# Filler matmuls that keep the tensor engine busy at the end of routing and the start of the expert phase, and a separate PSUM home for the last tile's ranks

A Trainium2 kernel in raw Bass, reviewed for correctness before it was run.

## The reference

~~~python
import math
import jax, jax.numpy as jnp
from jax import lax
import numpy as np
D_MODEL = 1024
BATCH = 1
SEQ = 1024
DEPTH = 1
DEC_BATCH = 1
DEC_SEQ = 32
PAST_LEN = 2048
CHUNK = 64
Q_BLOCK = 128
EPS = 1e-6
SB_HEADS = 8
SB_DIM = 64
SB_W = SB_HEADS * SB_DIM
MLA_HEADS = 8
MLA_NOPE = 64
MLA_ROPE = 32
MLA_V = 64
Q_RANK = 384
KV_RANK = 256
ROPE_THETA = 10000.0
MLA_W = MLA_HEADS * MLA_V
MIX_W = SB_W + MLA_W
SPLITS = (SB_W, 2 * SB_W, 3 * SB_W, 3 * SB_W + Q_RANK, 3 * SB_W + Q_RANK + KV_RANK)
IN_COLS = 3 * SB_W + Q_RANK + KV_RANK + MLA_ROPE
N_GROUPS = 4
EXP_PER_GROUP = 8
N_EXPERTS = N_GROUPS * EXP_PER_GROUP
TOP_K = 2
D_EXPERT = 256
kernel_name = 'streaming_hybrid_sb_mla_hmoe'
def rmsnorm(x, g):
    xf = x.astype(jnp.float32)
    y = xf * lax.rsqrt(jnp.mean(xf * xf, axis=-1, keepdims=True) + EPS)
    return (y * g.astype(jnp.float32)).astype(x.dtype)
def modulate(h, shift, scale):
    return h * (1 + scale[:, None, :]) + shift[:, None, :]
def rope_tables(pos):
    inv = ROPE_THETA ** (-jnp.arange(0, MLA_ROPE, 2, dtype=jnp.float32) / MLA_ROPE)
    ang = pos.astype(jnp.float32)[:, None] * inv[None, :]
    return jnp.cos(ang), jnp.sin(ang)
def rope(x, cos, sin):
    x1, x2 = jnp.split(x, 2, axis=-1)
    cos = cos.astype(x.dtype)
    sin = sin.astype(x.dtype)
    return jnp.concatenate([x1 * cos - x2 * sin, x1 * sin + x2 * cos], axis=-1)
def sb_attend(q, k, v, q_pos, k_pos):
    z = jnp.einsum('bqhd,bkhd->bhqk', q, k, preferred_element_type=jnp.float32) / math.sqrt(SB_DIM)
    allowed = k_pos[None, :] < q_pos[:, None]
    log_beta = jax.nn.log_sigmoid(z)
    log_1m = jnp.where(allowed, jax.nn.log_sigmoid(-z), 0.0)
    suffix = lax.cumsum(log_1m, axis=z.ndim - 1, reverse=True) - log_1m
    w = jnp.where(allowed, jnp.exp(log_beta + suffix), 0.0)
    return jnp.einsum('bhqk,bkhd->bqhd', w.astype(v.dtype), v)
def mla_attend(q, k, v, q_pos, k_pos):
    z = jnp.einsum('bqhd,bkhd->bhqk', q, k, preferred_element_type=jnp.float32) / math.sqrt(MLA_NOPE + MLA_ROPE)
    allowed = (k_pos // CHUNK)[None, :] <= (q_pos // CHUNK)[:, None]
    p = jax.nn.softmax(jnp.where(allowed, z, -1e30), axis=-1)
    return jnp.einsum('bhqk,bkhd->bqhd', p.astype(v.dtype), v)
def query_blocks(fn, q_sb, q_mla, pos):
    B, S = q_sb.shape[:2]
    if S <= Q_BLOCK:
        return fn(q_sb, q_mla, pos)
    nb = S // Q_BLOCK
    def split(a):
        return a.reshape(B, nb, Q_BLOCK, *a.shape[2:]).swapaxes(0, 1)
    out = lax.map(lambda args: fn(*args), (split(q_sb), split(q_mla), pos.reshape(nb, Q_BLOCK)))
    return out.swapaxes(0, 1).reshape(B, S, out.shape[-1])
def hier_moe(h, w_rg, b_rg, w_re, b_re, w_gate, w_up, w_down):
    def per_seq(hs):
        g_logits = jnp.dot(hs, w_rg, preferred_element_type=jnp.float32) + b_rg.astype(jnp.float32)
        g_prob = jax.nn.softmax(g_logits, axis=-1)
        g_sel = jnp.argmax(g_logits, axis=-1)
        p_g = jnp.take_along_axis(g_prob, g_sel[:, None], axis=-1)
        e_logits = jnp.dot(hs, w_re, preferred_element_type=jnp.float32) + b_re.astype(jnp.float32)
        e_logits = e_logits.reshape(hs.shape[0], N_GROUPS, EXP_PER_GROUP)
        e_in = jnp.take_along_axis(e_logits, g_sel[:, None, None], axis=1)[:, 0]
        top_v, top_i = lax.top_k(e_in, TOP_K)
        w2 = jax.nn.softmax(top_v, axis=-1) * p_g
        idx = g_sel[:, None] * EXP_PER_GROUP + top_i
        gates = jnp.einsum('ske,sk->se', jax.nn.one_hot(idx, N_EXPERTS, dtype=jnp.float32), w2)
        a = jnp.einsum('sd,edf->sef', hs, w_gate)
        b = jnp.einsum('sd,edf->sef', hs, w_up)
        act = jax.nn.silu(a) * b * gates[:, :, None].astype(a.dtype)
        return jnp.einsum('sef,efd->sd', act, w_down)
    return lax.map(per_seq, h)
def trunk_layer(x, c, pos, past, w):
    (w_ada, b_ada, g_mix, w_in, g_sb_q, g_sb_k, g_qa, w_qb, g_kva, w_kvb,
     g_mq_nope, g_mk_nope, g_mq_pe, g_mk_pe, w_out, g_ffn,
     w_rg, b_rg, w_re, b_re, w_gate, w_up, w_down) = w
    B, S, _ = x.shape
    mod = jnp.dot(jax.nn.silu(c), w_ada) + b_ada
    sh_a, sc_a, gt_a, sh_m, sc_m, gt_m = jnp.split(mod, 6, axis=-1)
    h = modulate(rmsnorm(x, g_mix), sh_a, sc_a)
    u = jnp.dot(h, w_in)
    q_sb, k_sb, v_sb, q_lat, kv_lat, kpe_raw = jnp.split(u, SPLITS, axis=-1)
    cos, sin = rope_tables(pos)
    q_sb = rmsnorm(q_sb.reshape(B, S, SB_HEADS, SB_DIM), g_sb_q)
    k_sb_new = rmsnorm(k_sb.reshape(B, S, SB_HEADS, SB_DIM), g_sb_k)
    v_sb_new = v_sb.reshape(B, S, SB_HEADS, SB_DIM)
    qm = jnp.dot(rmsnorm(q_lat, g_qa), w_qb).reshape(B, S, MLA_HEADS, MLA_NOPE + MLA_ROPE)
    q_nope = rmsnorm(qm[..., :MLA_NOPE], g_mq_nope)
    q_pe = rope(rmsnorm(qm[..., MLA_NOPE:], g_mq_pe), cos[:, None, :], sin[:, None, :])
    q_mla = jnp.concatenate([q_nope, q_pe], axis=-1)
    ckv_new = rmsnorm(kv_lat, g_kva)
    kpe_new = rope(rmsnorm(kpe_raw, g_mk_pe), cos, sin)
    if past is None:
        k_sb_all, v_sb_all, ckv_all, kpe_all = k_sb_new, v_sb_new, ckv_new, kpe_new
        k_pos = pos
    else:
        pk, pv, pc, pp = past
        k_sb_all = jnp.concatenate([pk, k_sb_new], axis=1)
        v_sb_all = jnp.concatenate([pv, v_sb_new], axis=1)
        ckv_all = jnp.concatenate([pc, ckv_new], axis=1)
        kpe_all = jnp.concatenate([pp, kpe_new], axis=1)
        k_pos = jnp.arange(pk.shape[1] + S, dtype=jnp.int32)
    T = ckv_all.shape[1]
    kv = jnp.dot(ckv_all, w_kvb).reshape(B, T, MLA_HEADS, MLA_NOPE + MLA_V)
    k_nope = rmsnorm(kv[..., :MLA_NOPE], g_mk_nope)
    v_mla = kv[..., MLA_NOPE:]
    k_mla = jnp.concatenate([k_nope, jnp.broadcast_to(kpe_all[:, :, None, :], (B, T, MLA_HEADS, MLA_ROPE))], axis=-1)
    def attend(qs_sb, qs_mla, qp):
        o_sb = sb_attend(qs_sb, k_sb_all, v_sb_all, qp, k_pos)
        o_mla = mla_attend(qs_mla, k_mla, v_mla, qp, k_pos)
        tq = qs_sb.shape[1]
        return jnp.concatenate([o_sb.reshape(B, tq, SB_W), o_mla.reshape(B, tq, MLA_W)], axis=-1)
    o = query_blocks(attend, q_sb, q_mla, pos)
    x = x + gt_a[:, None, :] * jnp.dot(o, w_out)
    h2 = modulate(rmsnorm(x, g_ffn), sh_m, sc_m)
    x = x + gt_m[:, None, :] * hier_moe(h2, w_rg, b_rg, w_re, b_re, w_gate, w_up, w_down)
    return x, (k_sb_new, v_sb_new, ckv_new, kpe_new)
def setup_inputs(seed: int = 0) -> dict:
    key = jax.random.key(seed)
    ks = iter(jax.random.split(key, 48))
    f32 = jnp.float32
    def nrm(shape, scale=1.0):
        return jax.random.normal(next(ks), shape, f32) * scale
    def gain(n):
        return 1.0 + nrm((DEPTH, n), 0.05)
    D = D_MODEL
    return {
        'x_prompt': nrm((BATCH, SEQ, D)),
        'x_sample': nrm((DEC_BATCH, DEC_SEQ, D)),
        'cache_sb_k': nrm((DEPTH, DEC_BATCH, PAST_LEN, SB_HEADS, SB_DIM)),
        'cache_sb_v': nrm((DEPTH, DEC_BATCH, PAST_LEN, SB_HEADS, SB_DIM)),
        'cache_mla_ckv': nrm((DEPTH, DEC_BATCH, PAST_LEN, KV_RANK)),
        'cache_mla_kpe': nrm((DEPTH, DEC_BATCH, PAST_LEN, MLA_ROPE)),
        'c_prompt': nrm((BATCH, D)),
        'c_sample': nrm((DEC_BATCH, D)),
        'w_ada': nrm((DEPTH, D, 6 * D), 0.5 * D ** -0.5),
        'b_ada': nrm((DEPTH, 6 * D), 0.02),
        'g_mix': gain(D),
        'w_in': nrm((DEPTH, D, IN_COLS), D ** -0.5),
        'g_sb_q': gain(SB_DIM),
        'g_sb_k': gain(SB_DIM),
        'g_qa': gain(Q_RANK),
        'w_qb': nrm((DEPTH, Q_RANK, MLA_HEADS * (MLA_NOPE + MLA_ROPE)), Q_RANK ** -0.5),
        'g_kva': gain(KV_RANK),
        'w_kvb': nrm((DEPTH, KV_RANK, MLA_HEADS * (MLA_NOPE + MLA_V)), KV_RANK ** -0.5),
        'g_mq_nope': gain(MLA_NOPE),
        'g_mk_nope': gain(MLA_NOPE),
        'g_mq_pe': gain(MLA_ROPE),
        'g_mk_pe': gain(MLA_ROPE),
        'w_out': nrm((DEPTH, MIX_W, D), MIX_W ** -0.5),
        'g_ffn': gain(D),
        'w_rg': nrm((DEPTH, D, N_GROUPS), D ** -0.5),
        'b_rg': nrm((DEPTH, N_GROUPS), 0.01),
        'w_re': nrm((DEPTH, D, N_EXPERTS), D ** -0.5),
        'b_re': nrm((DEPTH, N_EXPERTS), 0.01),
        'w_gate': nrm((DEPTH, N_EXPERTS, D, D_EXPERT), D ** -0.5),
        'w_up': nrm((DEPTH, N_EXPERTS, D, D_EXPERT), D ** -0.5),
        'w_down': nrm((DEPTH, N_EXPERTS, D_EXPERT, D), D_EXPERT ** -0.5),
    }
def reference(x_prompt, x_sample, cache_sb_k, cache_sb_v, cache_mla_ckv, cache_mla_kpe,
              c_prompt, c_sample, w_ada, b_ada, g_mix, w_in, g_sb_q, g_sb_k, g_qa, w_qb,
              g_kva, w_kvb, g_mq_nope, g_mk_nope, g_mq_pe, g_mk_pe, w_out, g_ffn,
              w_rg, b_rg, w_re, b_re, w_gate, w_up, w_down):
    weights = (w_ada, b_ada, g_mix, w_in, g_sb_q, g_sb_k, g_qa, w_qb, g_kva, w_kvb,
               g_mq_nope, g_mk_nope, g_mq_pe, g_mk_pe, w_out, g_ffn,
               w_rg, b_rg, w_re, b_re, w_gate, w_up, w_down)
    pos_p = jnp.arange(x_prompt.shape[1], dtype=jnp.int32)
    pos_s = cache_sb_k.shape[2] + jnp.arange(x_sample.shape[1], dtype=jnp.int32)
    yp, ys = x_prompt, x_sample
    st_p, st_s = [], []
    for l in range(DEPTH):
        wl = tuple(wt[l] for wt in weights)
        yp, sp = trunk_layer(yp, c_prompt, pos_p, None, wl)
        ys, ss = trunk_layer(ys, c_sample, pos_s,
                             (cache_sb_k[l], cache_sb_v[l], cache_mla_ckv[l], cache_mla_kpe[l]), wl)
        st_p.append(sp)
        st_s.append(ss)
    sb_k_prompt = jnp.stack([s[0] for s in st_p])
    sb_v_prompt = jnp.stack([s[1] for s in st_p])
    ckv_prompt = jnp.stack([s[2] for s in st_p])
    kpe_prompt = jnp.stack([s[3] for s in st_p])
    sb_k_sample = jnp.stack([s[0] for s in st_s])
    sb_v_sample = jnp.stack([s[1] for s in st_s])
    ckv_sample = jnp.stack([s[2] for s in st_s])
    kpe_sample = jnp.stack([s[3] for s in st_s])
    return (yp, ys, sb_k_prompt, sb_v_prompt, ckv_prompt, kpe_prompt,
            sb_k_sample, sb_v_sample, ckv_sample, kpe_sample)
_drawn_inputs = setup_inputs
def setup_inputs(seed=0):
    import zlib
    import numpy as np
    out = dict(_drawn_inputs(seed))
    spreads = {}
    factors = {'cache_sb_k': 5.928,
     'cache_mla_ckv': 5.691,
     'cache_mla_kpe': 8.0,
     'g_sb_q': 8.0,
     'g_qa': 8.0,
     'w_qb': 2.675,
     'g_mq_nope': 8.0,
     'g_mk_nope': 8.0,
     'g_mq_pe': 8.0,
     'g_ffn': 3.109,
     'b_rg': 8.0,
     'b_re': 8.0}
    for name, (base, spread) in spreads.items():
        noise = np.random.default_rng([zlib.crc32(name.encode()), seed]).standard_normal(out[name].shape)
        drawn = base * np.exp(spread * noise) if base else spread * noise
        out[name] = __import__('jax').numpy.asarray(drawn.astype(out[name].dtype))
    for name, factor in factors.items():
        out[name] = (out[name] * factor).astype(out[name].dtype)
    return out
~~~

## The kernel before

This version passed the check below.

Parts that the change does not touch are left out, as marked.

~~~python
from contextlib import ExitStack
import numpy as np
import concourse.bass as bass
from concourse import mybir
F32 = mybir.dt.float32
BF16 = mybir.dt.bfloat16
U32 = mybir.dt.uint32
I32 = mybir.dt.int32
ALU = mybir.AluOpType
ACT = mybir.ActivationFunctionType
AX = mybir.AxisListType
P = 128
D = 1024
KD = D // P
SEQ, DEC, PAST = 1024, 32, 2048
PT = SEQ // P
NT = PT + 1
TOK = SEQ + DEC
SBH, SBD = 8, 64
MH, NOPE, ROPE, MV = 8, 64, 32, 64
MK = NOPE + ROPE
PT_ROWS = SEQ // P
MKT = MK + PT_ROWS
QR, KR = 384, 256
SBW = SBH * SBD
INC = 3 * SBW + QR + KR + ROPE
EPS = 1e-6
NEG = -1e30
NG, EPG, NE, DE = 4, 8, 32, 256
SB_SCALE = SBD ** -0.5
MLA_SCALE = MK ** -0.5
PTILES = PAST // P
SKEYS = PAST + DEC
REGION = 9 * P
PAD = TOK
FIXED = 4
RANKS = EPG * 2 - FIXED // 2
WHOLE, THREE = 1, 9
ROWS = {}
# ... lines 40 to 44 left out
ROWW = _at
W_IN_PARTS = ((3 * SBW, INC), (0, SBW), (SBW, 2 * SBW), (2 * SBW, 3 * SBW))
VEC = {"b_ada": (0, 48), "g_mix": (48, 56), "g_ffn": (56, 64), "c_prompt": (64, 72), "c_sample": (72, 80)}
# ... lines 48 to 63 left out
class Memory:
    def __init__(self, nc, stack):
        self.nc, self.stack = nc, stack
    def sb(self, name, shape, dt=F32):
        t = self.stack.enter_context(self.nc.sbuf_tensor(name, shape, dt))
        return t
    def ps(self, name, shape, dt=F32):
        return self.stack.enter_context(self.nc.psum_tensor(name, shape, dt))
    def sems(self, names):
        made = [self.nc.alloc_semaphore(n) for n in names.split()]
        USED.extend(made)
        return made
USED = []
# ... lines 77 to 90 left out
def phase_a(nc, io, g):
    with ExitStack() as stack:
        m = Memory(nc, stack)
        COLS, CHUNKS = 2 * D, 4
        KC = KD // CHUNKS
        BLOCKS = COLS // 512
        CT = 512 // P
# ... lines 98 to 166 left out
        def _(pe):
            pe.wait_ge(const_ready, 1)
            pe.wait_ge(vec_in, 16 * len(VEC))
            nc.tensor.transpose(ps_vec[:, 0:80], vrows[:], g.ident[0:80, 0:80]).then_inc(vec_t, 1)
            pe.wait_ge(row_in, 16 * len(ROWS))
            nc.tensor.matmul(ps_row[:, 0:512], lhsT=ones1[:], rhs=grow[0:1, 0:512], start=True, stop=True)
            nc.tensor.matmul(ps_row[:, 512:ROWW], lhsT=ones1[:], rhs=grow[0:1, 512:ROWW], start=True,
                             stop=True).then_inc(row_mm, 1)
            pe.wait_ge(silu_done, 1)
            def sums(c):
# ... lines 177 to 231 left out
def phase_b(nc, io, g):
    with ExitStack() as stack:
# ... lines 234 to 252 left out
        UL = m.ps("b_UL", [P, 2, 512])
        TA, TB, X = (m.ps(n, [P, 512]) for n in ("b_TA", "b_TB", "b_X"))
# ... lines 255 to 280 left out
        PAIR = 2 * SBD
# ... lines 282 to 285 left out
        def _(sp):
            def queries_out(i):
                T = width(i)
# ... lines 289 to 346 left out
        def _(pe):
# ... lines 348 to 354 left out
            def hT_of(i):
                T = width(i)
# ... lines 357 to 360 left out
                end.then_inc(ht_mm, 1)
            def project(dst, c0, c1, T, sem, follow=False):
                for k in range(KD):
                    if follow:
# ... lines 365 to 371 left out
            def back(i, part):
                T = width(i)
# ... lines 374 to 498 left out
        def _(act):
            def x_stats(i):
                T = width(i)
# ... lines 502 to 506 left out
            def back(i, parts=(0, 1)):
                T = width(i)
# ... lines 509 to 615 left out
        def _(dve):
# ... lines 617 to 619 left out
            def xn_of(i):
                T = width(i)
# ... lines 622 to 640 left out
            def back(i, part):
                T = width(i)
# ... lines 643 to 808 left out
def phase_cd(nc, io, g):
    with ExitStack() as stack:
        m = Memory(nc, stack)
        ROWG = P // DEC
# ... lines 813 to 837 left out
        BLOCKS, CT = 4, 4
        wa = g.key_region.rearrange("p (b n) -> p b n", b=2)
        S, M = (m.ps(n, [P, 512]) for n in ("c_S", "c_M"))
        wa_in = g.wa_in
        sum_mm, sum_out, mod_mm, mod_done = m.sems("c_sum_mm c_sum_out c_mod_mm c_mod_done")
        A, B, C, DB, E, F = (m.ps(n, [P, 512]) for n in ("c_A", "c_B", "c_C", "c_D", "c_E", "c_F"))
# ... lines 844 to 863 left out
        GROUPS = (2, 3, 0, 1)
        BATCHES = [(b * 4, min(4, PTILES + 1 - b * 4)) for b in range((PTILES + 4) // 4)]
# ... lines 866 to 873 left out
        def _(sp):
# ... lines 875 to 877 left out
            def body(t, b, n):
                rows = bass.ds(t * P, P)
                if later(t, 1):
# ... lines 881 to 883 left out
                    parts_in(t)
                sp.dma_start(v_s[:, bass.ds(t, 1), :], io["cache_sb_v"][rows, :].unsqueeze(1)).then_inc(v_in, 16)
                if later(t, 1):
                    sp.wait_ge(sum_mm, t - 1)
# ... lines 888 to 939 left out
        def _(pe):
# ... lines 941 to 1032 left out
            def products(n, a):
                O = (C, DB)[n % 2]
# ... lines 1035 to 1152 left out
        def _(dve):
# ... lines 1154 to 1177 left out
            def modulation(t, b, n):
# ... lines 1179 to 1182 left out
                for j in range(BLOCKS):
                    at = 2 * KD * (half + 1) + j * CT
                    nc.vector.tensor_tensor(g.modT[:, at:at + CT, :],
                                            M[:].rearrange("p (t c) -> p t c", t=CT)[:, :, 32 * j:32 * j + 2],
                                            g.vecT[:, at:at + CT].unsqueeze(2).broadcast_to([P, CT, 2]),
                                            ALU.add).then_inc(mod_done, 1)
            def top(t, b=0, n=0, keys=P):
# ... lines 1190 to 1194 left out
            def largest():
                top(PTILES, keys=DEC)
                dve.wait_ge(top_done, PTILES + 1)
                nc.vector.tensor_reduce(sm[:, 2:4], tops[:], AX.X, ALU.max, negate=True).then_inc(mx_done, 1)
            def scan(a):
                dve.wait_ge(left_done, a + 1)
# ... lines 1201 to 1251 left out
            step(nc.vector.tensor_tensor(g.scale_m[:], g.scale_m[:],
                                         g.vecT[:, a:b].unsqueeze(2).broadcast_to([P, KD, 2]), ALU.mult))
def phase_e(nc, io, g):
    with ExitStack() as stack:
        m = Memory(nc, stack)
        PAIRS = SBH // 2
        UNITS = [(t, p) for t in range(PT) for p in range(PAIRS)]
        NU = len(UNITS)
# ... lines 1260 to 1266 left out
        Z = m.ps("e_Z", [P, 2, SEQ])
        T = [m.ps(n, [P, 512]) for n in ("e_TA", "e_TB", "e_TC")]
        BANKS = len(T)
        O = m.ps("e_O", [P, 512])
        OS, OM = O[:, 0:P], O[:, P:2 * P]
# ... lines 1272 to 1282 left out
        SPLIT = PT // 2
# ... lines 1284 to 1287 left out
        PER = [len(fills(n)) for n in range(NU)]
# ... lines 1289 to 1292 left out
        OWNER = [latent for n in range(NU) for latent in range(2) for i in range(PER[n])]
        COUNT = [before(n) + i + 1 for n in range(NU) for latent in range(2) for i in range(PER[n])]
# ... lines 1295 to 1308 left out
        def _(pool):
# ... lines 1310 to 1321 left out
            def scale(n):
                t, p = UNITS[n]
                W = (t + 1) * P
# ... lines 1325 to 1346 left out
        def _(pe):
            def sticks(n):
# ... lines 1349 to 1357 left out
                for c in range(0, W, 512):
                    c1 = min(c + 512, W)
                    for hh in range(2):
                        r = slice(hh * SBD, (hh + 1) * SBD)
                        end = nc.tensor.matmul(Z[:, hh, at + c:at + c1], lhsT=q_s[r, b, p, :], rhs=keys[r, p, c:c1],
                                               start=True, stop=True)
                end.then_inc(zs_mm, 1)
            def latents(n):
# ... lines 1366 to 1372 left out
                for hh in range(2):
# ... lines 1374 to 1376 left out
                    for c in range(0, W, 512):
                        c1 = min(c + 512, W)
                        end = nc.tensor.matmul(Z[:, hh, at + c:at + c1], lhsT=g.q_hidden[:, b, h, :],
                                               rhs=g.kT_hidden[:, h, c:c1], start=True, stop=True)
                    end.then_inc(zm_mm, 1)
            def bank_free(k):
                if k >= BANKS:
                    pe.wait_ge(tm_out if OWNER[k - BANKS] else ts_out, COUNT[k - BANKS])
            def sticks_turned(n):
                for i, blocks in enumerate(fills(n)):
# ... lines 1387 to 1389 left out
                    for s, (hh, j) in enumerate(blocks):
                        end = nc.tensor.transpose(T[k % BANKS][:, s * P:(s + 1) * P], stick[:, n % 2, hh, j * P:(j + 1) * P],
                                                  g.ident[:])
                    end.then_inc(ts_mm, 1)
            def latents_turned(n):
                for i, blocks in enumerate(fills(n)):
# ... lines 1396 to 1399 left out
                    for s, (hh, j) in enumerate(blocks):
                        end = nc.tensor.transpose(T[k % BANKS][:, s * P:(s + 1) * P], w[:, hh, at + j * P:at + (j + 1) * P],
                                                  g.ident[:])
                    end.then_inc(tm_mm, 1)
            def product(n, out, weights, values):
# ... lines 1405 to 1482 left out
        def _(dve):
# ... lines 1484 to 1497 left out
            def largest(n, hh):
                t, p = UNITS[n]
                at = scores_at(t, 1)
                dve.wait_ge(zm_mm, 2 * n + 1 + hh)
                nc.vector.tensor_reduce(sm[:, n % 2, hh:hh + 1], Z[:, hh, at:at + (t + 1) * P], AX.X, ALU.max, negate=True
                                        ).then_inc(max_done, 1)
            def shares(n):
# ... lines 1505 to 1522 left out
def phase_fr(nc, io, g):
    with ExitStack() as stack:
        m = Memory(nc, stack)
        ORDER = [0, PT] + list(range(1, PT))
        GW = 8
# ... lines 1528 to 1540 left out
        LROWS = NE * REGION // P
# ... lines 1542 to 1557 left out
        pick = m.sb("f_pick", [P, 2, 2, NE])
        both = m.sb("f_both", [P, 2, NE])
        cum = m.sb("f_cum", [P, NT + 1, NE])
        at = m.sb("f_at", [P, 2])
        dest = m.sb("f_dest", [P, 2, 2], U32)
        soft = m.sb("f_soft", [P, 2, 3])
        pair = m.sb("f_pair", [P, NT, 2, 2], U32)
        count = m.sb("f_count", [P, NE])
        cmax = m.sb("f_cmax", [1, 1])
        key = m.sb("f_key", [P, NE])
        own = m.sb("f_own", [NE, 1])
        rank = m.sb("f_rank", [NE, 1])
        free = m.sb("f_free", [NE, 1])
        base = m.sb("f_base", [NE, 1])
        spot = m.sb("f_spot", [NE, NE])
        keyi = m.sb("f_keyi", [1, NE], I32)
        orderf = m.sb("f_orderf", [1, NE])
        second_half = m.sb("f_second_half", [1, NE])
        gsum = m.sb("f_gsum", [P, NG])
        gkey = m.sb("f_gkey", [P, NG, NG])
        grank = m.sb("f_grank", [P, NG])
        ei = m.sb("f_ei", [NE, 1], I32)
        C = [m.ps(f"f_C{b}", [P, D]) for b in range(2)]
        B = m.ps("f_B", [P, D])
        R = m.ps("f_R", [P, 512])
        K = m.ps("f_K", [P, 512])
        w_in = g.wo_in
        x_in = m.sems("f_x_in0 f_x_in1")
        st_x2 = m.sems("f_st_x0 f_st_x1")
        listed = m.sems("f_listed0 f_listed1")
        (r_in, z_out, row_mm, row_act, row_dve, oT_mm, oT_done, pr_mm, x2_done, ssq, rms, h2_done,
         h2T_mm, h2T_done, rt_mm, lg_done, diff, soft_done, both_done, rank_mm, dest_done, st_h2, dve_step,
         pool_step, pad_done, sorted_done, pr_half, x2_half, sq_half, h2_half, h2T_half_mm, h2T_half) = m.sems(
            "f_r_in f_z_out f_row_mm f_row_act f_row_dve f_oT_mm f_oT_done f_pr_mm f_x2_done f_ssq "
            "f_rms f_h2_done f_h2T_mm f_h2T_done f_rt_mm f_lg_done f_diff f_soft_done f_both_done f_rank_mm "
            "f_dest_done f_st_h2 f_dve_step f_pool_step f_pad_done f_sorted_done "
            "f_pr_half f_x2_half f_sq_half f_h2_half f_h2T_half_mm f_h2T_half")
        END = NT - 1
        HALVES = (slice(0, D // 2), slice(D // 2, D))
        SIDE = 1 << 16
        block = stack.enter_context(nc.Block())
        def tile(n):
            i = ORDER[n]
            return i, DEC if i == PT else P, int(i == PT)
        SPREADS = [(rows[:, 0, 0, :], g.modT[:, 16:24, 0]), (rows[:, 1, 0, :], g.scale_m[:, :, 0]),
                   (rows[:, 2, 0, :], g.modT[:, 24:32, 0]), (rows[:, 0, 1, :], g.modT[:, 16:24, 1]),
                   (rows[:, 1, 1, :], g.scale_m[:, :, 1]), (rows[:, 2, 1, :], g.modT[:, 24:32, 1]),
                   (g.gate_m[:, 0, :], g.modT[:, 40:48, 0]), (g.gate_m[:, 1, :], g.modT[:, 40:48, 1])]
        BANKS = [B, C[1], B, C[1], B, C[1], C[1], B]
        @block.sync
        def _(sp):
            def rows_in(n):
                i, T, side = tile(n)
                if n >= 2:
                    sp.wait_ge(x2_done, n - 1)
                src = io["x_sample"] if side else io["x_prompt"][i * P:(i + 1) * P, :]
                sp.dma_start(xr[0:T, n % 2], src).then_inc(x_in[n % 2], 16)
# ... lines 1615 to 1620 left out
            for n in range(NT):
                i, T, side = tile(n)
                sp.wait_ge(x2_done, n + 1)
                sp.dma_start(io["y"][i * P:i * P + T, :], x2[0:T, n % 2]).then_inc(st_x2[n % 2], 16)
                if n + 2 < NT:
# ... lines 1626 to 1644 left out
        def _(pool):
# ... lines 1646 to 1653 left out
            for n in range(NT):
                i, T, side = tile(n)
                pool.wait_ge(dest_done, n + 1)
                for k in range(2):
                    nc.gpsimd.indirect_dma_start(
# ... lines 1659 to 1662 left out
        def _(pe):
            def spread(s):
# ... lines 1665 to 1668 left out
                for k in range(KD):
                    end = nc.tensor.transpose(BANKS[s][:, k * P:(k + 1) * P],
                                              col[:, k:k + 1].broadcast_to([P, P]), g.ident[:])
                end.then_inc(row_mm, 1)
            def sample_turned():
                for k in range(KD):
                    end = nc.tensor.transpose(K[:, k * DEC:(k + 1) * DEC], o[0:DEC, k * P:(k + 1) * P],
                                              g.ident[0:DEC, 0:DEC])
                end.then_inc(oT_mm, 1)
            def project(n, c, ks):
# ... lines 1679 to 1692 left out
            def turned(n):
                i, T, side = tile(n)
                if n == END:
                    pe.wait_ge(h2_half, 1)
                else:
# ... lines 1698 to 1703 left out
                for k in range(KD):
                    if n == END and k == KD // 2:
                        end.then_inc(h2T_half_mm, 1)
                        pe.wait_ge(h2_done, n + 1)
                    end = nc.tensor.transpose(B[:, k * P:k * P + T], h2[0:T, k * P:(k + 1) * P], g.ident[0:T, 0:T])
                end.then_inc(h2T_mm, 1)
            def routed(n):
                i, T, side = tile(n)
                if n == END:
                    pe.wait_ge(h2T_half, 1)
                else:
                    pe.wait_ge(h2T_done, n + 1)
                if n:
                    pe.wait_ge(lg_done, n)
                else:
                    pe.wait_ge(r_in, 32)
                for k in range(KD):
                    if n == END and k == KD // 2:
                        pe.wait_ge(h2T_done, n + 1)
                    end = nc.tensor.matmul(R[0:T, 0:GW + NE], lhsT=h2T[:, k, 0:T], rhs=wr[:, k, :],
                                           start=k == 0, stop=k == KD - 1)
                end.then_inc(rt_mm, 1)
            def ranked(n):
                i, T, side = tile(n)
                pe.wait_ge(both_done, n + 1)
                if n:
                    pe.wait_ge(dest_done, n)
                else:
                    pe.wait_ge(oT_done, 1)
                nc.tensor.matmul(K[0:T, 0:NE], lhsT=g.tri[0:T, 0:T], rhs=both[0:T, n % 2, :], start=True, stop=False)
                nc.tensor.matmul(K[0:T, 0:NE], lhsT=g.ones[:, 0:T], rhs=cum[:, n, :], start=False, stop=True
                                 ).then_inc(rank_mm, 1)
            spread(0)
            spread(1)
            sample_turned()
            for n in range(NT + 2):
                if n < NT:
                    i, T, side = tile(n)
                    if n >= 2:
                        pe.wait_ge(x2_done, n - 1)
                    if side:
                        pe.wait_ge(row_dve, 4)
                        sample_projected(n).then_inc(pr_mm, 1)
                    else:
                        if n == 0:
                            pe.wait_ge(w_in[0], 16)
                        end = project(n, 0, range(KD))
                        if n == END:
                            end.then_inc(pr_half, 1)
                        if n == 0:
                            spread(2)
                            spread(3)
                            pe.wait_ge(w_in[1], 16)
                        project(n, 1, range(4))
                        if n == 0:
                            spread(4)
                            spread(5)
                if 1 <= n <= NT:
                    turned(n - 1)
                if n < NT and not side:
                    project(n, 1, range(4, KD)).then_inc(pr_mm, 1)
                    if n == 0:
                        spread(6)
                        spread(7)
                if 1 <= n <= NT:
                    routed(n - 1)
                if n >= 2:
                    ranked(n - 2)
            nc.tensor.matmul(R[:, 2 * NE:3 * NE], lhsT=g.ones[:], rhs=cum[:, NT, :], start=True, stop=True
                             ).then_inc(rank_mm, 1)
            pe.wait_ge(sorted_done, 1)
            nc.tensor.matmul(R[0:1, 3 * NE:4 * NE], lhsT=own[:], rhs=spot[:], start=True, stop=True).then_inc(rank_mm, 1)
        @block.scalar
        def _(act):
            def spread_out(s):
                act.wait_ge(row_mm, s + 1)
                nc.scalar.activation(SPREADS[s][0], BANKS[s][:], ACT.Copy).then_inc(row_act, 1)
            def sample_out():
                act.wait_ge(oT_mm, 1)
                nc.scalar.activation(oT[:], K[:, 0:KD * DEC].rearrange("p (k t) -> p k t", t=DEC), ACT.Copy
                                     ).then_inc(oT_done, 1)
            def h2_out(n):
                i, T, side = tile(n)
                if n == END:
                    act.wait_ge(h2T_half_mm, 1)
                else:
                    act.wait_ge(h2T_mm, n + 1)
                if n:
                    act.wait_ge(rt_mm, n)
                if n == END:
                    for done, k in ((h2T_half, 0), (h2T_done, KD // 2)):
                        if k:
                            act.wait_ge(h2T_mm, n + 1)
                        nc.scalar.activation(h2T[:, k:k + KD // 2, :],
# ... lines 1798 to 1802 left out
            def norm_halves(n):
# ... lines 1804 to 1809 left out
                nc.scalar.activation(half_st[:, 1:2], half_st[:, 0:1], ACT.Identity, bias=g.eps[:]).then_inc(sq_half, 1)
                act.wait_ge(x2_done, n + 1)
                nc.scalar.activation(junk[:, HALVES[1]], x2[:, b, HALVES[1]], ACT.Square, scale=D ** -0.5,
                                     accum_out=st[:, b, 0:1]).then_inc(ssq, 1)
# ... lines 1814 to 1816 left out
            def norm(n):
                i, T, side = tile(n)
                act.wait_ge(x2_done, n + 1)
                if n >= 2:
                    act.wait_ge(h2_done, n - 1)
# ... lines 1822 to 1826 left out
            def exponents(n):
# ... lines 1828 to 1832 left out
                nc.scalar.activation(soft[0:T, b, 1:2], top[0:T, b, 1:2], ACT.Exp
                                     ).then_inc(soft_done, 1)
                if n < END - 1:
                    nc.scalar.activation(st[0:1, 0, 3:4], g.eps[0:1], ACT.Sqrt)
            nc.scalar.activation(st[0:1, 0, 3:4], g.eps[0:1], ACT.Sqrt)
# ... lines 1838 to 1841 left out
            for n in range(NT + 1):
                if n:
                    h2_out(n - 1)
                if n < END:
                    norm(n)
                elif n == END:
                    norm_halves(n)
                else:
                    exponents(END - 1)
                if n and n != END:
                    exponents(n - 1)
        @block.vector
        def _(dve):
            step = Steps(dve, dve_step)
            V = nc.vector
# ... lines 1857 to 1859 left out
            def constants():
# ... lines 1861 to 1871 left out
                step(V.tensor_scalar(first_row[:], idx[:], float(REGION), None, ALU.mult))
                step(V.memset(cum[:, 0, :], 0.0))
                step(V.tensor_copy(cum[0:1, 0, :], first_row[0:1, :]))
                step(V.tensor_scalar(ei[:], pair[0:NE, 0, 0, 0:1].bitcast(I32), EPG - 1, None, ALU.bitwise_and))
                step(V.tensor_scalar(rank[:], ei[:], 0.0, None, ALU.is_equal))
# ... lines 1877 to 1885 left out
            def residual(n):
                i, T, side = tile(n)
                b = n % 2
                if n == END:
                    dve.wait_ge(st_x2[b], 16 * (n // 2))
                    dve.wait_ge(x_in[b], 16 * (n // 2) + 16)
                    for sem, value, done, cols in ((pr_half, 1, x2_half, HALVES[0]), (pr_mm, n + 1, x2_done, HALVES[1])):
                        dve.wait_ge(sem, value)
                        step(V.tensor_tensor(x2[:, b, cols], C[b][:, cols], rows[:, 0, 0, cols], ALU.mult))
# ... lines 1895 to 1906 left out
                dve.wait_ge(x_in[b], 16 * (n // 2) + 16)
                V.tensor_tensor(x2[0:T, b], x2[0:T, b], xr[0:T, b], ALU.add).then_inc(x2_done, 1)
            def normed(n):
                i, T, side = tile(n)
# ... lines 1911 to 1913 left out
                if n:
                    dve.wait_ge(h2T_mm, n)
                    dve.wait_ge(st_h2, 16 * n)
                if n == END:
                    for done, cols in ((h2_half, HALVES[0]), (h2_done, HALVES[1])):
                        step(V.scalar_tensor_tensor(h2[:, cols], x2[:, b, cols], st[:, b, 2:3], rows[:, 1, 0, cols],
# ... lines 1920 to 1925 left out
            def picked(n):
# ... lines 1927 to 1934 left out
                step(V.max_index(gat[0:T], gtop[0:T], lg[0:T, 0:GW]))
                step(V.tensor_tensor(og[0:T], idx[0:T, 0:NG], gat[0:T, 0:1].broadcast_to([T, NG]), ALU.is_equal))
                step(V.tensor_scalar(og[0:T], og[0:T], -NEG, NEG, ALU.mult, ALU.add))
                step(V.tensor_tensor(masked[0:T].rearrange("p (a e) -> p a e", e=EPG),
                                     lg[0:T, GW:].rearrange("p (a e) -> p a e", e=EPG),
                                     og[0:T].unsqueeze(2).broadcast_to([T, NG, EPG]), ALU.add))
                step(V.max(etop[0:T], masked[0:T]))
                step(V.max_index(eat[0:T], etop[0:T], masked[0:T]))
                step(V.tensor_scalar(top[0:T, b, 0:1], gtop[0:T, 0:1], -1.0, None, ALU.mult))
                V.tensor_tensor(top[0:T, b, 1:2], etop[0:T, 1:2], etop[0:T, 0:1], ALU.subtract).then_inc(diff, 1)
                dve.wait_ge(diff, n + 1)
                step(V.tensor_tensor(pick[0:T, b], idx[0:T].unsqueeze(1).broadcast_to([T, 2, NE]),
                                     eat[0:T, 0:2].unsqueeze(2).broadcast_to([T, 2, NE]), ALU.is_equal))
                step(V.tensor_tensor(both[0:T, b], pick[0:T, b, 0, :], pick[0:T, b, 1, :], ALU.add))
                if T < P:
                    step(V.tensor_copy(cum[:, n + 1, :], cum[:, n, :]))
                V.tensor_tensor(cum[0:T, n + 1, :], cum[0:T, n, :], both[0:T, b], ALU.add).then_inc(both_done, 1)
            def placed(n):
                i, T, side = tile(n)
                b = n % 2
                dve.wait_ge(soft_done, n + 1)
                weight = pair[0:T, i, :, 1].bitcast(F32)
                step(V.tensor_scalar(soft[0:T, b, 2:3], soft[0:T, b, 1:2], 1.0, soft[0:T, b, 0:1],
                                     ALU.add, ALU.mult))
                step(V.reciprocal(weight[:, 0:1], soft[0:T, b, 2:3]))
                step(V.tensor_tensor(weight[:, 1:2], weight[:, 0:1], soft[0:T, b, 1:2], ALU.mult))
                dve.wait_ge(rank_mm, n + 1)
                step(V.tensor_tensor(pick[0:T, b], pick[0:T, b],
                                     K[0:T, 0:NE].unsqueeze(1).broadcast_to([T, 2, NE]), ALU.mult))
                step(V.tensor_reduce(at[0:T], pick[0:T, b], AX.X, ALU.add))
                if n >= 2:
                    dve.wait_ge(listed[b], 32 * (n // 2))
                V.tensor_copy(dest[0:T, b, :], at[0:T]).then_inc(dest_done, 1)
            spread_out(0)
            constants()
            for s in range(2, len(SPREADS), 2):
                spread_out(s)
            for n in range(NT + 2):
                if n < NT:
                    residual(n)
                    if n >= 2:
                        placed(n - 2)
                    normed(n)
                if 1 <= n <= NT:
                    picked(n - 1)
                if n >= NT:
                    placed(n - 2)
            dve.wait_ge(rank_mm, NT + 1)
            step(V.tensor_tensor(count[:], R[:, 2 * NE:3 * NE], first_row[:], ALU.subtract))
            groups = lambda ap: ap.rearrange("p (a e) -> p a e", e=EPG)
            step(V.tensor_reduce(gsum[:], groups(count[:]), AX.X, ALU.add))
            step(V.scalar_tensor_tensor(gsum[:], gsum[:], float(NG), idx[:, 0:NG], ALU.mult, ALU.add))
            step(V.tensor_tensor(gkey[:], gsum[:].unsqueeze(1).broadcast_to([P, NG, NG]),
                                 gsum[:].unsqueeze(2).broadcast_to([P, NG, NG]), ALU.is_gt))
            step(V.tensor_reduce(grank[:], gkey[:], AX.X, ALU.add))
            step(V.scalar_tensor_tensor(grank[:], grank[:], -float(NG - 1), grank[:], ALU.add, ALU.mult))
            step(V.scalar_tensor_tensor(key[:], count[:], float(NE), idx[:], ALU.mult, ALU.add))
            sortable = groups(key[:])[:, :, 1:]
            step(V.scalar_tensor_tensor(sortable, grank[:].unsqueeze(2).broadcast_to([P, NG, EPG - 1]), -SIDE / 2.0, sortable,
                                        ALU.mult, ALU.add))
            step(V.tensor_tensor(eq[0:NE], key[0:NE], g.ident[0:NE, 0:NE], ALU.mult))
            step(V.tensor_reduce(own[:], eq[0:NE], AX.X, ALU.add))
            others = eq[0:NE, 0:NE - FIXED]
# ... lines 1998 to 2036 left out
def phase_g(nc, io, g):
    with ExitStack() as stack:
        m = Memory(nc, stack)
        FT = DE // P
        ROWSETS = 4
        blocks = expert_blocks()
        NB = len(blocks)
        wgu, wd = g.w_gu, g.w_down
        SLOTS = len(wgu)
# ... lines 2046 to 2071 left out
        X = m.ps("g_X", [P, D])
        GU = m.ps("g_GU", [P, 2 * DE])
        H = m.ps("g_H", [P, 512])
        Y = [m.ps(f"g_Y{b}", [P, D]) for b in range(2)]
# ... lines 2076 to 2083 left out
        block = stack.enter_context(nc.Block())
        def long_lists(engine, body, with_expert=False):
            longest = engine.value_load(g.longest[0:1, 0:1], min_val=0, max_val=TOK)
            done = engine.alloc_register("done")
# ... lines 2088 to 2099 left out
        def scatter(rows, li, sem):
            nc.gpsimd.indirect_dma_start(out=io["y"][:, :], in_=rows, in_offset=None,
                                         out_offset=bass.IndirectOffsetOnAxis(ap=li[:, 0:1], axis=0),
                                         bounds_check=TOK - 1, oob_is_err=False,
                                         compute_op=ALU.add).then_inc(sem, 16)
        def gather(r, li, sem):
            nc.gpsimd.indirect_dma_start(out=xg[r][:], out_offset=None, in_=g.h2_dram[:, :],
                                         in_offset=bass.IndirectOffsetOnAxis(ap=li[:, 0:1], axis=0),
                                         bounds_check=TOK - 1, oob_is_err=False).then_inc(sem, 16)
        def transposes(r):
            rows = xg[r][:].rearrange("p (c k) -> p k c", k=KD)
            for k in range(KD):
                end = nc.tensor.transpose(X[:, k * P:(k + 1) * P], rows[:, k, :], g.ident[:])
            return end
        def gate_up(b, slots):
# ... lines 2115 to 2120 left out
        def hid_transposes():
            cols = hid[:].rearrange("p (c k) -> p k c", k=FT)
            for k in range(FT):
                end = nc.tensor.transpose(H[:, k * P:(k + 1) * P], cols[:, k, :], g.ident[:])
            return end
        def down(b, slots):
# ... lines 2127 to 2140 left out
        def _(sp):
# ... lines 2142 to 2159 left out
            def long_body(e, row, n):
# ... lines 2161 to 2164 left out
                sp.sem_inc(l_free, 1)
            long_lists(sp, long_body, True)
        @block.gpsimd
        def _(pool):
# ... lines 2169 to 2180 left out
            LAG = ROWSETS + 2
# ... lines 2182 to 2188 left out
            def long_body(e, row, n):
# ... lines 2190 to 2197 left out
                scatter(y[:, 0, :], l_li, l_st)
            long_lists(pool, long_body, True)
        @block.tensor
        def _(pe):
# ... lines 2202 to 2204 left out
                pe.wait_ge(xT_done, b + 1)
                if b:
                    pe.wait_ge(hid_done, b)
                gate_up(b % 2, slots_of(b)).then_inc(gu_mm, 1)
            def rows_turned(b):
                pe.wait_ge(xg_in[b % ROWSETS], 16 * (b // ROWSETS) + 16)
                if b:
                    pe.wait_ge(xT_done, b)
                transposes(b % ROWSETS).then_inc(xT_mm, 1)
            def second_products(b):
                for p, _, _, _ in blocks[b]:
                    pe.wait_ge(wd_in[place[p]], 16 * nth[p] + 16)
                pe.wait_ge(hT_done, b + 1)
                if b >= 2:
                    pe.wait_ge(y_done, b - 1)
                down(b % 2, slots_of(b)).then_inc(dn_mm, 1)
            def hidden_turned(b):
                pe.wait_ge(hid_done, b + 1)
                if b:
                    pe.wait_ge(hT_done, b)
                hid_transposes().then_inc(hT_mm, 1)
            rows_turned(0)
            rows_turned(1)
            for b in range(NB + 1):
                if b < NB:
                    first_products(b)
                if b:
                    second_products(b - 1)
                if b + 2 < NB:
                    rows_turned(b + 2)
                if b < NB:
                    hidden_turned(b)
            def long_body(e, row, n):
                pe.wait_ge(l_xg, n * 16 + 16)
                transposes(0).then_inc(l_xT_mm, 1)
                pe.wait_ge(l_xT, n + 1)
                pe.wait_ge(l_w, n * 48 + 48)
                gate_up(0, [0]).then_inc(l_gu, 1)
                pe.wait_ge(l_hid, n + 1)
                hid_transposes().then_inc(l_hT_mm, 1)
                pe.wait_ge(l_hT, n + 1)
                down(0, [0]).then_inc(l_dn, 1)
            long_lists(pe, long_body)
        @block.scalar
        def _(act):
# ... lines 2250 to 2253 left out
            AHEAD = 9
# ... lines 2255 to 2284 left out
        def _(dve):
# ... lines 2286 to 2296 left out
            def shares(li, mark):
                mark(nc.vector.tensor_scalar(side[:, 0:1], li[:, 0:1], float(SEQ), None, ALU.is_lt))
                mark(nc.vector.tensor_scalar(side[:, 1:2], li[:, 0:1], float(SEQ), None, ALU.is_ge))
                mark(nc.vector.tensor_scalar(share[:], g.gate_m[:, 0, :], side[:, 0:1], None, ALU.mult))
                mark(nc.vector.scalar_tensor_tensor(share[:], g.gate_m[:, 1, :], side[:, 1:2], share[:],
                                                    ALU.mult, ALU.add))
            def weighted(b, li):
# ... lines 2304 to 2343 left out
INPUTS = ("x_prompt", "x_sample", "cache_sb_k", "cache_sb_v", "cache_mla_ckv", "cache_mla_kpe", "c_prompt",
# ... lines 2345 to 2347 left out
def program(nc, io):
    USED.clear()
    g = Shared()
    with ExitStack() as stack:
        m = Memory(nc, stack)
        g.qs_dram = nc.dram_tensor("qs_dram", [SBH // 2, P, TOK], F32, kind="Internal").ap()
        g.ks_dram = nc.dram_tensor("ks_dram", [SBH // 2, P, TOK], F32, kind="Internal").ap()
        g.h2_dram = nc.dram_tensor("h2_dram", [TOK, D], F32, kind="Internal").ap()
        g.list_dram = nc.dram_tensor("list_dram", [NE * REGION, 2], U32, kind="Internal").ap()
        g.qm_dram = nc.dram_tensor("qm_dram", [MH, MK, TOK], F32, kind="Internal").ap()
        g.ident = m.sb("ident", [P, P])
        g.tri = m.sb("tri", [P, P])
        g.ones = m.sb("ones", [P, P])
        g.eps = m.sb("eps", [P, 1])
        g.rows = m.sb("rows", [P, ROWW])
# ... lines 2363 to 2375 left out
        g.wo_in = [nc.alloc_semaphore("wo_in0"), nc.alloc_semaphore("wo_in1")]
        g.prev_in = nc.alloc_semaphore("prev_in0")
        g.q_in = [nc.alloc_semaphore("q_in0"), nc.alloc_semaphore("q_in1")]
        with ExitStack() as keys:
# ... lines 2380 to 2389 left out
            g.wa_in = [nc.alloc_semaphore("wa_in0"), nc.alloc_semaphore("wa_in1")]
            with ExitStack() as weights:
# ... lines 2392 to 2400 left out
                g.early = mixed.enter_context(nc.sbuf_tensor("early", [P, 1536], F32, side="right"))
# ... lines 2402 to 2404 left out
                g.kc_in, g.cc_in = ([nc.alloc_semaphore(f"c_{n}{b}") for b in range(2)]
                                    for n in ("kc", "cc"))
                phase_b(nc, io, g)
            g.sample_region = mixed.enter_context(nc.sbuf_tensor("o_s", [P, D], F32, side="right"))
# ... lines 2409 to 2421 left out
            g.oT = mixed.enter_context(nc.sbuf_tensor("oT", [P, PT, KD, P], F32, side="right"))
            phase_e(nc, io, g)
        m = Memory(nc, stack)
        g.gate_m = m.sb("gate_m", [P, 2, D])
        g.over = m.sb("over", [1, NE], I32)
        g.taken = m.sb("taken", [1, NE], I32)
# ... lines 2428 to 2459 left out
def kernel(**inputs):
    import concourse.bacc as bacc
    from concourse.bass_utils import run_bass_kernel_spmd
    nc = bacc.Bacc("TRN2", target_bir_lowering=False, num_devices=1)
    shapes = {
        "x_prompt": (SEQ, D), "x_sample": (DEC, D), "cache_sb_k": (PAST, SBW), "cache_sb_v": (PAST, SBW),
# ... lines 2466 to 2468 left out
    for name in INPUTS:
# ... lines 2470 to 2472 left out
        io[name] = nc.dram_tensor(name, a.shape, mybir.dt.from_np(a.dtype), kind="ExternalInput").ap()
    arrays["rope"] = rope_table()
    io["rope"] = nc.dram_tensor("rope", arrays["rope"].shape, F32, kind="ExternalInput").ap()
# ... lines 2476 to 2479 left out
    for name, shape, _ in outs:
        io[name] = nc.dram_tensor(name, shape, F32, kind="ExternalOutput").ap()
    io["y"] = nc.dram_tensor("y", (TOK, D), F32, kind="ExternalOutput").ap()
# ... lines 2483 to 2488 left out
~~~

## The change

The tail of `phase_fr` leaves TensorE waiting on long VectorE chains, and the start of `phase_g` leaves it waiting for the first gathered rows (`xg_in[0]`), so its clock gate falls back to half rate. The change issues small fp32 identity matmuls (`awake`, and nine before `rows_turned(0)`) whose results nobody reads, to keep the array warm. It also places the last tile's rank product in the idle accumulator `C[1]` instead of `K`. That product then no longer waits for VectorE to finish placing the previous tile.

~~~diff
--- before.py
+++ after.py
@@ -1580,8 +1580,10 @@
         C = [m.ps(f"f_C{b}", [P, D]) for b in range(2)]
         B = m.ps("f_B", [P, D])
         R = m.ps("f_R", [P, 512])
         K = m.ps("f_K", [P, 512])
+        def ranks(n):
+            return C[(END + 1) % 2] if n == END else K
         w_in = g.wo_in
         x_in = m.sems("f_x_in0 f_x_in1")
         st_x2 = m.sems("f_st_x0 f_st_x1")
         listed = m.sems("f_listed0 f_listed1")
@@ -1726,14 +1728,18 @@
             def ranked(n):
                 i, T, side = tile(n)
                 pe.wait_ge(both_done, n + 1)
                 if n:
-                    pe.wait_ge(dest_done, n)
+                    pe.wait_ge(dest_done, n if n < END else 1)
                 else:
                     pe.wait_ge(oT_done, 1)
-                nc.tensor.matmul(K[0:T, 0:NE], lhsT=g.tri[0:T, 0:T], rhs=both[0:T, n % 2, :], start=True, stop=False)
-                nc.tensor.matmul(K[0:T, 0:NE], lhsT=g.ones[:, 0:T], rhs=cum[:, n, :], start=False, stop=True
+                here = ranks(n)[0:T, 0:NE]
+                nc.tensor.matmul(here, lhsT=g.tri[0:T, 0:T], rhs=both[0:T, n % 2, :], start=True, stop=False)
+                nc.tensor.matmul(here, lhsT=g.ones[:, 0:T], rhs=cum[:, n, :], start=False, stop=True
                                  ).then_inc(rank_mm, 1)
+            def awake(times):
+                for _ in range(times):
+                    nc.tensor.matmul(C[(END + 1) % 2][:, 512:768], lhsT=g.ident[:], rhs=rows[:, 0, 0, 0:256], start=True, stop=True)
             spread(0)
             spread(1)
             sample_turned()
             for n in range(NT + 2):
@@ -1757,8 +1763,13 @@
                         project(n, 1, range(4))
                         if n == 0:
                             spread(4)
                             spread(5)
+                if n == NT:
+                    pe.wait_ge(x2_done, END)
+                    awake(5)
+                if n == NT + 1:
+                    awake(3)
                 if 1 <= n <= NT:
                     turned(n - 1)
                 if n < NT and not side:
                     project(n, 1, range(4, KD)).then_inc(pr_mm, 1)
@@ -1770,10 +1781,12 @@
                 if n >= 2:
                     ranked(n - 2)
             nc.tensor.matmul(R[:, 2 * NE:3 * NE], lhsT=g.ones[:], rhs=cum[:, NT, :], start=True, stop=True
                              ).then_inc(rank_mm, 1)
+            awake(6)
             pe.wait_ge(sorted_done, 1)
             nc.tensor.matmul(R[0:1, 3 * NE:4 * NE], lhsT=own[:], rhs=spot[:], start=True, stop=True).then_inc(rank_mm, 1)
+            awake(4)
         @block.scalar
         def _(act):
             def spread_out(s):
                 act.wait_ge(row_mm, s + 1)
@@ -1959,9 +1972,9 @@
                 step(V.reciprocal(weight[:, 0:1], soft[0:T, b, 2:3]))
                 step(V.tensor_tensor(weight[:, 1:2], weight[:, 0:1], soft[0:T, b, 1:2], ALU.mult))
                 dve.wait_ge(rank_mm, n + 1)
                 step(V.tensor_tensor(pick[0:T, b], pick[0:T, b],
-                                     K[0:T, 0:NE].unsqueeze(1).broadcast_to([T, 2, NE]), ALU.mult))
+                                     ranks(n)[0:T, 0:NE].unsqueeze(1).broadcast_to([T, 2, NE]), ALU.mult))
                 step(V.tensor_reduce(at[0:T], pick[0:T, b], AX.X, ALU.add))
                 if n >= 2:
                     dve.wait_ge(listed[b], 32 * (n // 2))
                 V.tensor_copy(dest[0:T, b, :], at[0:T]).then_inc(dest_done, 1)
@@ -2222,8 +2235,10 @@
                 pe.wait_ge(hid_done, b + 1)
                 if b:
                     pe.wait_ge(hT_done, b)
                 hid_transposes().then_inc(hT_mm, 1)
+            for _ in range(9):
+                nc.tensor.matmul(X[:, 0:256], lhsT=g.ident[:], rhs=g.gate_m[:, 0, 0:256], start=True, stop=True)
             rows_turned(0)
             rows_turned(1)
             for b in range(NB + 1):
                 if b < NB:
~~~

## The check

The check is the build for the chip, then a run in the instruction-level simulator with its race detector on. The run must end, and the outputs must be finite and agree with the reference within bounds. The ways it can end:

A. it passes
B. a data race: two accesses to the same memory (SBUF, PSUM or DRAM) that nothing orders, a PSUM bank conflict among them
C. a semaphore race: a wait that different increments can meet, or an increment or clear that is not ordered with a wait and can change what the wait sees
D. deadlock or hang: instructions wait on each other for ever, whether the build finds the cycle, the simulator stops, or the run times out
E. NaN or inf turns up in an output or on the way
F. wrong values: finite, but they differ from the reference by more than the check allows
G. a read of memory that was never written or still holds another tile's data, or an access out of bounds
H. the build refuses the kernel: no space, an operand or instruction that the hardware rules do not allow, or a check of the builder such as low-precision accumulation
I. the chip stops the program with an error

## The review, before the run

Constants: NT = 9 and END = 8, so `C[(END + 1) % 2]` is `C[1]`. PSUM in `phase_fr` is C0 (2 banks), C1 (2), B (2), R (1) and K (1), exactly eight. Every tensor is therefore bank aligned. `C[1][:, 0:32]` lies in C1's first bank and `C[1][:, 512:768]` in its second.

**Reuse of C[1].** The projections alternate by tile parity, since `residual` reads `C[b]` with `b = n % 2`. The last user of C1 is tile 7, and tile 8 uses C0. The new `pe.wait_ge(x2_done, END)` asks for 8 increments. `x2_done` rises once per residual, and `residual(7)` gives the eighth after its read of C1. All `awake` calls and `ranked(8)` come later in PE order. The early spreads through C1 ended in trips 0 and 1. Safe.

**Relaxed wait in `ranked`.** For n = 8 the wait falls from `dest_done` 8 to 1. The old value guarded K against `placed(7)`, and K is no longer written for tile 8. `both` and `cum[:, 8]` remain covered by `both_done` 9. The later matmul into `R[:, 64:96]` needs `picked(8)` to be done with R; `both_done` 9 comes after that read.

**rank_mm.** Nine `ranked` calls plus the count matmul give 10, and the final one gives 11. VectorE waits for n + 1 in `placed(n)`, then NT + 1 = 10. PE may now reach 10 before VectorE waits for 8. All increments come from one in-order engine and the waits are `>=`, so the producer only runs ahead. No filler increments anything.

**Bank conflicts.** While `placed(7)` reads K, PE writes C1 and R. While `placed(8)` reads C1's first bank, PE runs the R matmul and `awake(6)` in C1's second bank. While VectorE reads the counts from R, PE is again in C1's second bank. The next R write waits for `sorted_done`. These are all different banks. The last tile already splits C0 by halves the same way.

**Accumulation bits.** A matmul with `start=True` clears its own 2 KiB bank, as the Trainium skill's PSUM page says. No filler runs between the two halves of `ranked(8)`, and it would hit the other bank anyway. Project's split group is closed before trip 9.

**Operands.** `rows[:, 0, 0, :]` is filled by `spread_out(0)`, and PE has waited for `row_dve` 4 in the sample trip. `g.ident` is constant. Shapes agree: [128,128] by [128,256] into [128,256], all fp32 and within one bank. Nothing unwritten is read.

**Phase G.** The nine matmuls read `g.gate_m[:, 0, 0:256]`, written in the previous block by `spread_out(6)` and held by the program-level stack. They write `X[:, 0:256]`, which `rows_turned(0)` overwrites in PE order before `xT_mm` lets anyone read. `shares` only reads `gate_m`.

**Deadlock.** The added `x2_done` wait is already implied: `turned(7)` in trip 8 needs normalised tile 7. The relaxed wait only removes an edge. `ranked(8)` still needs only `picked(8)`, which runs before `placed(7)` on VectorE.

**Names.** `ranks` uses `END` before its textual definition but is called only later. `for _` is local to its function.

**Numerics.** The last tile's ranks are the same two products in another bank, and `placed` reads through the same `ranks(n)`.

**Least trust.** The trailing `awake(4)` has no semaphore. It reads `rows`, whose SBUF is released with the phase, and writes a bank that the next phase reuses. What orders it is the end of `nc.Block()`, an all-engine barrier that must also drain PE. The PSUM side is safe anyway if phase G's H takes that bank, since PE writes it first, in order. The SBUF side rests on that drain. A hidden local called `ranks` in the omitted VectorE lines would break the build, but nothing shown suggests one.

Chances: A 91%, B 4%, C 1%, D 1%, E 0.5%, F 1%, G 0.5%, H 1%, I 0%.

Forecast: A.

## The result

The version passed the check. It also gave the right result on a Trainium2 chip.

## An earlier try

An earlier version of this change failed with a data race:

~~~text
PsumBankConflict: PSUM bank conflict (core 0): DVE READ(f_K) and the earlier PE WRITE(f_K) both use PSUM bank 7, partitions 0-31, and nothing orders them: the earlier instruction is PE instruction #3382 and engine DVE is only synchronized with PE instructions through #3377. Two engines may not access one 2048-byte PSUM bank within the same 32-partition quadrant at the same time, reads included and whether or not their bytes overlap (here partitions 0-127 on PE and 0-127 on DVE): the bank is one single-ported RAM per partition and the hardware does not arbitrate. On trn2 the NEFF runs to completion and NRT reports TRAINIUM_NC_ERROR_TYPE_PSUM_COLLISION (NRT_EXEC_COMPLETED_WITH_ERR, code 1004), a colliding read can return corrupted data and a colliding Activation or DVE write is mostly dropped; measured for every pairing of a PE write, an Activation read or write and a DVE read or write in one block, clean across quadrants and across banks. Order the two with a semaphore wait, or put them on different banks. (neuron-cc's scheduler fences such pairs, in a pass concourse does not run; Tile serializes the accesses to each PSUM bank.)
[cut]
~~~

From that version to this one:

~~~diff
--- before.py
+++ after.py
@@ -1575,18 +1575,20 @@
         second_half = m.sb("f_second_half", [1, NE])
         gsum = m.sb("f_gsum", [P, NG])
         gkey = m.sb("f_gkey", [P, NG, NG])
         grank = m.sb("f_grank", [P, NG])
         ei = m.sb("f_ei", [NE, 1], I32)
         C = [m.ps(f"f_C{b}", [P, D]) for b in range(2)]
         B = m.ps("f_B", [P, D])
         R = m.ps("f_R", [P, 512])
         K = m.ps("f_K", [P, 512])
+        def ranks(n):
+            return C[(END + 1) % 2] if n == END else K
         w_in = g.wo_in
         x_in = m.sems("f_x_in0 f_x_in1")
         st_x2 = m.sems("f_st_x0 f_st_x1")
         listed = m.sems("f_listed0 f_listed1")
         (r_in, z_out, row_mm, row_act, row_dve, oT_mm, oT_done, pr_mm, x2_done, ssq, rms, h2_done,
          h2T_mm, h2T_done, rt_mm, lg_done, diff, soft_done, both_done, rank_mm, dest_done, st_h2, dve_step,
          pool_step, pad_done, sorted_done, pr_half, x2_half, sq_half, h2_half, h2T_half_mm, h2T_half) = m.sems(
             "f_r_in f_z_out f_row_mm f_row_act f_row_dve f_oT_mm f_oT_done f_pr_mm f_x2_done f_ssq "
             "f_rms f_h2_done f_h2T_mm f_h2T_done f_rt_mm f_lg_done f_diff f_soft_done f_both_done f_rank_mm "
@@ -1721,28 +1723,28 @@
                     if n == END and k == KD // 2:
                         pe.wait_ge(h2T_done, n + 1)
                     end = nc.tensor.matmul(R[0:T, 0:GW + NE], lhsT=h2T[:, k, 0:T], rhs=wr[:, k, :],
                                            start=k == 0, stop=k == KD - 1)
                 end.then_inc(rt_mm, 1)
             def ranked(n):
                 i, T, side = tile(n)
                 pe.wait_ge(both_done, n + 1)
                 if n:
-                    pe.wait_ge(dest_done, max(n - 1, 1))
+                    pe.wait_ge(dest_done, n if n < END else 1)
                 else:
                     pe.wait_ge(oT_done, 1)
-                here = K[0:T, n % 2 * NE:(n % 2 + 1) * NE]
+                here = ranks(n)[0:T, 0:NE]
                 nc.tensor.matmul(here, lhsT=g.tri[0:T, 0:T], rhs=both[0:T, n % 2, :], start=True, stop=False)
                 nc.tensor.matmul(here, lhsT=g.ones[:, 0:T], rhs=cum[:, n, :], start=False, stop=True
                                  ).then_inc(rank_mm, 1)
             def awake(times):
                 for _ in range(times):
-                    nc.tensor.matmul(C[(END + 1) % 2][:, 0:256], lhsT=g.ident[:], rhs=rows[:, 0, 0, 0:256], start=True, stop=True)
+                    nc.tensor.matmul(C[(END + 1) % 2][:, 512:768], lhsT=g.ident[:], rhs=rows[:, 0, 0, 0:256], start=True, stop=True)
             spread(0)
             spread(1)
             sample_turned()
             for n in range(NT + 2):
                 if n < NT:
                     i, T, side = tile(n)
                     if n >= 2:
                         pe.wait_ge(x2_done, n - 1)
                     if side:
@@ -1965,19 +1967,19 @@
                 b = n % 2
                 dve.wait_ge(soft_done, n + 1)
                 weight = pair[0:T, i, :, 1].bitcast(F32)
                 step(V.tensor_scalar(soft[0:T, b, 2:3], soft[0:T, b, 1:2], 1.0, soft[0:T, b, 0:1],
                                      ALU.add, ALU.mult))
                 step(V.reciprocal(weight[:, 0:1], soft[0:T, b, 2:3]))
                 step(V.tensor_tensor(weight[:, 1:2], weight[:, 0:1], soft[0:T, b, 1:2], ALU.mult))
                 dve.wait_ge(rank_mm, n + 1)
                 step(V.tensor_tensor(pick[0:T, b], pick[0:T, b],
-                                     K[0:T, n % 2 * NE:(n % 2 + 1) * NE].unsqueeze(1).broadcast_to([T, 2, NE]), ALU.mult))
+                                     ranks(n)[0:T, 0:NE].unsqueeze(1).broadcast_to([T, 2, NE]), ALU.mult))
                 step(V.tensor_reduce(at[0:T], pick[0:T, b], AX.X, ALU.add))
                 if n >= 2:
                     dve.wait_ge(listed[b], 32 * (n // 2))
                 V.tensor_copy(dest[0:T, b, :], at[0:T]).then_inc(dest_done, 1)
             spread_out(0)
             constants()
             for s in range(2, len(SPREADS), 2):
                 spread_out(s)
             for n in range(NT + 2):
~~~

## Which parts matter

Each of these was run through the same check:

- the change without its part at lines 1761 to 1761 (from `if 1 <= n <= NT:`) of the kernel before: passed the check
- the change without its part at lines 2226 to 2226 (from `rows_turned(0)`) of the kernel before: passed the check

## Why

The earlier try decides what matters most here. It kept every tile's ranks in `K`, gave alternate tiles separate columns with `here = K[0:T, n % 2 * NE:(n % 2 + 1) * NE]`, and relaxed the wait to `pe.wait_ge(dest_done, max(n - 1, 1))`. For tile 8, TensorE could then write the new ranks while `placed(7)` still read `K`. For tiles 1 to 7, `both_done` n + 1 already comes after `placed(n - 1)` in VectorE's order.

The tool reported "DVE READ(f_K) and the earlier PE WRITE(f_K) both use PSUM bank 7, partitions 0-31, and nothing orders them". The two tiles' columns did not overlap, but the bank was the same. The Trainium skill's PSUM page gives the rule: two engines must be kept apart by bank and 32-partition quadrant, not by address.

The passing version restores `dest_done` n for tiles 1 to 7, so `ranked(n)` waits until `placed(n - 1)` has finished with `K`. Only tile 8 (END = NT - 1 = 8) has the loose wait, and `ranks(n)` moves it to `C[(END + 1) % 2]`, which is `C[1]`.

That move is needed because VectorE runs `picked(8)` and then `placed(7)` in trip 9. `both_done` reaches 9 before `placed(7)` reads `K`, so `ranked(8)` may run during that read. Keeping tile 8 in `K` with a wait of 1 would bring the conflict back (not run).

`C[1]` is free by then. Projections alternate by parity, so tile 7 is its last owner and tile 8 uses `C[0]`. `residual(7)` gives the eighth `x2_done`, and `pe.wait_ge(x2_done, END)` asks for 8.

The printed order gives a second guard. VectorE runs `residual(7)` before `picked(6)` in trip 7, and `ranked(6)` in trip 8 waits for `both_done` 7. The run without the hunk in the trip loop drops that wait together with `awake(5)` and `awake(3)`, and it passed. So `ranked(8)` and the later fillers do not need the wait. No run drops the wait alone.

The fillers also moved, from `C[(END + 1) % 2][:, 0:256]` to `[:, 512:768]`. A `[P, D]` fp32 tensor covers two 2 KiB banks. The ranks use columns 0 to 31 of the first and the fillers use the second.

This separates `awake(6)` from `placed(8)`, because no wait on `placed(8)` stands between `ranked(8)` and `awake(6)` on TensorE. Left at 0:256, the fillers could collide with that read or overwrite the ranks (not run).

The counts hold. Nine `ranked` calls and the count matmul raise `rank_mm` to 10, the value of `dve.wait_ge(rank_mm, NT + 1)`. Fillers carry no increment. TensorE may now be further ahead when `placed(7)` waits for 8, but every increment comes from the one engine in order.

Writer and reader agree on the place: the matmuls use `ranks(n)[0:T, 0:NE]` and so does the multiply in `placed`. Leaving `K` in the reader alone would have read tile 7's ranks, and leaving it in the writer alone would have read what tile 7's projection left in `C[1]` (neither was run).

In `phase_g` the nine fillers write `X[:, 0:256]`, and `rows_turned(0)` follows on the same engine and overwrites it. The run without them passed too, so they are not what correctness rests on.

The evidence does not isolate the trailing `awake(4)`, which carries no increment. The full version passes with it, but the printed lines do not show how the block's end orders it against the next phase.

## On a chip

The printed result says the version also gave the right result on a Trainium2 chip, so correctness there does not rest on the simulator alone. Nothing shown says whether the fillers keep the array at full clock or save time: the Trainium skill's TensorE page ties the clock to recent activity in a free-running window, and no timing is printed.

## The review in hindsight

The forecast was right, and the deciding step was the bank account. The review saw that the old wait "guarded K against `placed(7)`, and K is no longer written for tile 8". It then checked the new home against the fillers: "While `placed(8)` reads C1's first bank, PE runs the R matmul and `awake(6)` in C1's second bank."

Those two steps cover the two changes of bank that separate this version from the earlier try, which kept tile 8's ranks in the `K` bank and had its fillers in the first bank of `C[1]`.

The remark that the added `x2_done` wait is already implied fits the run without that hunk. The review supported it through `turned(7)`, whose wait for that tile lies in lines left out. A fully printed path was available: `ranked(6)` waits for `both_done` 7, which VectorE raises after `residual(7)`.

The place it trusted least, the trailing `awake(4)`, did no harm. The review rested it on a drain at the end of the block, which no run above isolates. The layout it assumed from the declaration order agrees with the tool text of the earlier try, which puts `f_K` in bank 7.

## What to carry to other kernels

When a wait that protects a PSUM buffer is loosened, check that the later write no longer shares a 2 KiB bank and quadrant with the read it can now meet, and that its new place is free by then. Other columns of the same bank are not enough: the earlier try failed on disjoint columns of one bank. Find the trips in which the producer can now run ahead, and check each against what the reader is still reading. Give filler matmuls the same check, since each is a real PSUM write that needs a bank and quadrant where it meets no access of another engine that nothing orders against it, and columns that hold nothing still to be read.
